# A change to a kernel

A Trainium2 kernel in raw Bass. Each change is traced through the code before it is run; then its result is given, and at the end why.

## The inputs

From the reference program:

~~~python
D_MODEL = 1024
BATCH = 1
SEQ = 256
DEPTH = 1
GRID_W = 64
CTX_LEN = 256
N_MIXERS = 2
N_A_LAYERS = (DEPTH + N_MIXERS - 1) // N_MIXERS
N_B_LAYERS = DEPTH // N_MIXERS
EPS = 1e-6
HG_EXPAND = 128
HG_HEADS = D_MODEL // HG_EXPAND
HG_DK = HG_EXPAND
HG_DV = D_MODEL // HG_HEADS
HG_F = HG_HEADS * HG_DK
CHUNK = 64
D_RNN = D_MODEL
LRU_BLOCKS = 4
LRU_BW = D_RNN // LRU_BLOCKS
LRU_CONV_W = 4
LRU_C = 8.0
D_FF = 2816
FFN_CONV_W = 3
RET_HEADS = 4
RET_DK = 128
RET_DV = 256
RET_CHUNK = 128
SWA_HEADS = 8
SWA_KV_HEADS = 2
SWA_DH = 64
WINDOW = 128
D_FF_2 = 4 * D_MODEL
RET_QK = RET_HEADS * RET_DK
RET_V = RET_HEADS * RET_DV
SWA_Q = SWA_HEADS * SWA_DH
SWA_KV = SWA_KV_HEADS * SWA_DH
IN_SPLITS = (RET_QK, RET_QK, RET_V, RET_V, SWA_Q, SWA_KV, SWA_KV, D_MODEL, D_MODEL)
D_IN = sum(IN_SPLITS)
SPLIT_IDX = tuple(int(i) for i in np.cumsum(IN_SPLITS)[:-1])
_drawn_inputs = setup_inputs
def setup_inputs(seed=0):
    out = dict(first_inputs(seed))
    for name, value in second_inputs(seed + 1).items():
        if name != "x":
            out[name + "_2"] = value
    return out
def setup_inputs(seed=0):
    import zlib
    import numpy as np
    out = dict(_drawn_inputs(seed))
    spreads = {}
    factors = {'hg_lb_logits': 8.0,
     'hg_gnorm': 2.758,
     'ffn_conv_b': 2.94,
     'sinks_2': 3.299,
     'post_mix_norm_2': 3.718,
     'pre_mlp_norm_2': 12.264,
     'post_mlp_norm_2': 15.99}
    for name, (base, spread) in spreads.items():
        noise = np.random.default_rng([zlib.crc32(name.encode()), seed]).standard_normal(out[name].shape)
        drawn = base * np.exp(spread * noise) if base else spread * noise
        out[name] = __import__('jax').numpy.asarray(drawn.astype(out[name].dtype))
    for name, factor in factors.items():
        out[name] = (out[name] * factor).astype(out[name].dtype)
    return out
~~~

## The kernel

This version passes the check below. Parts that the changes do not touch are left out, as marked.

~~~python
from contextlib import ExitStack
import numpy as np
import concourse.bass as bass
from concourse import mybir
F32 = mybir.dt.float32
F32R = mybir.dt.float32r
I32 = mybir.dt.int32
ACT = mybir.ActivationFunctionType
ALU = mybir.AluOpType
AX = mybir.AxisListType.X
P = 128
D = 1024
KT = D // P
T = 256
TC = 2 * T
EPS = 1e-6
RING = 4
# ... lines 18 to 23 stand in the diff
NCH = T // CH
D_FF = 2816
JF = D_FF // P
R_HEADS = 4
R_DV = 256
S_HEADS = 8
S_DH = 64
D_FF2 = 4096
JM = D_FF2 // P
# ... lines 33 to 41 left out
N_MLP = N_MOUT + KT
N_ALL = N_MLP + 2 * JM
T_QS, T_KS, T_VS, T_QR, T_KR, T_VR, T_GR, T_GS, T_GT = 0, 4, 5, 6, 10, 14, 22, 30, 38
# ... lines 45 to 51 left out
N_PAR = _at
CON = {"ident": 0, "ones": P, "scan": 2 * P, "decay": 2 * P + 2 * TC, "dist": 2 * P + 2 * TC + 3 * P * R_HEADS}
N_CON = CON["dist"] + 3 * P
ARENA = 14080
FAR = 1e30
def constants():
# ... lines 58 to 67 left out
    for h in range(R_HEADS):
        lg = np.log(np.float32(1.0) - np.exp2(np.float32(-5.0 - h)))
        d0 = np.where(i >= j, np.exp(lg * np.maximum(i - j, 0)), 0.0)
        at = CON["decay"] + 3 * P * h
# ... lines 72 to 76 left out
    prev = np.where(k > q, q + P - k, FAR)
# ... lines 78 to 85 left out
HIGH_BANKS = (4, 5, 6, 7)
# ... lines 87 to 95 left out
class Chunk:
    def __init__(self, base, m=0, i=0, per=0):
        assert per % RING == 0
        self.n = i * per + (base + m)
        self.slot = (base + m) % RING
        self.round = i * (per // RING) + (base + m) // RING
        self.least = base + m
def build(nc, tok_in, cc_in, ada_in, stream_in, par_in, con_in, msk_in, sink_in, out):
    ctx = ExitStack()
    with ctx:
# ... lines 106 to 108 left out
        def S(name):
            if name not in sems:
                sems[name] = ctx.enter_context(nc.semaphore(name))
            return sems[name]
        raw = [sb(f"raw{i}", D) for i in range(RING)]
        w_hi = [sb(f"w_hi{i}", D, F32R) for i in range(RING)]
        w_lo = [sb(f"w_lo{i}", D, F32R) for i in range(RING)]
        con = sb("con", N_CON)
        msk = sb("msk", 4 * CH, I32)
        par = sb("par", N_PAR)
        sink = sb("sink", S_HEADS)
        cc = sb("cc", 2 * KT)
        xres = sb("xres", KT * T)
        tok = sb("tok", KT * TC)
        wide = sb("wide", KT * TC)
        h_hi = sb("h_hi", KT * TC, F32R)
        h_lo = sb("h_lo", KT * TC, F32R)
# ... lines 126 to 129 left out
        psum = [ctx.enter_context(nc.psum_tensor(f"bank{i}", [P, 512], F32)) for i in range(8)]
        ident = con[:, 0:P]
        ones = con[:, P:2 * P]
        scan_mask = [con[:, CON["scan"] + d * TC:CON["scan"] + (d + 1) * TC] for d in range(2)]
        dist = con[:, CON["dist"]:CON["dist"] + 3 * P]
        used = [0]
        def part(cols):
            used[0] += cols
            assert used[0] <= ARENA
            return arena[:, used[0] - cols:used[0]]
        def p1(name, k=0, n=1):
            return par[:, bass.ds(k + PAR[name], n)]
# ... lines 142 to 146 left out
        cs = tiny(2 * KT)
# ... lines 148 to 150 left out
        lb_m = tiny(16)
        lb_d = tiny(32)
        mod = tiny(ADA)
        mod_c = tiny(ADA_FIRST)
        gain_l = tiny(KT)
        gain_c = tiny(KT)
        gain_2 = tiny(KT)
        sink_neg = tiny(S_HEADS)
        s_max = [tiny(2) for _ in range(2)]
        s_neg = [tiny(2) for _ in range(2)]
        s_sum = [tiny(2) for _ in range(2)]
        s_sink = [tiny(2) for _ in range(2)]
        s_den = [tiny(2) for _ in range(2)]
        v_mean = tiny(8)
        rstd = part(TC)
# ... lines 166 to 175 stand in the diff
        sc_T = part(8 * CH)
        v_cur = part(4 * P)
        o_sq = part(T)
# ... lines 179 to 184 stand in the diff
        u_f = [part(T) for _ in range(2)]
        m_relu = [part(T) for _ in range(2)]
        used[0] = TC
        s_q = part(4 * T)
        s_k = part(T)
        s_v = part(T)
        r_q = part(4 * T)
        r_k = part(4 * T)
        r_v = part(8 * T)
        gate_r = part(8 * T)
# ... lines 195 to 210 left out
        def gate_dst(t):
            dst, k = (silu_g, t - T_GR) if t < T_GS else (gate_s, t - T_GS) if t < T_GT else (gate_r, t - T_GT)
# ... lines 213 to 215 left out
        e_qe = wide[:, 512:1024]
        e_ke = wide[:, 1024:1536]
        e_qd = wide[:, 1536:2048]
        e_kd = wide[:, 2048:3072]
        v_T = [wide[:, 3072:3584], wide[:, 3584:4096]]
        def kv_at(d, s):
            c = s - 1 if d == 0 else NCH - s
            col = 0 if s == 0 else {(0, 1): 1, (0, 3): 2, (1, 2): 3, (0, 2): 1, (1, 1): 2, (1, 3): 3}[d, s]
            return psum[6 + (d if s == 0 else c % 2)][:, col * P:(col + 1) * P]
        v_all = tok
# ... lines 226 to 232 stand in the diff
        def lo(dve, c):
            if c.least >= N_ALL:
                return
            dve.wait_ge(S("split_hi"), c.n + 1)
            dve.tensor_tensor(w_lo[c.slot][:, :], raw[c.slot][:, :], w_hi[c.slot][:, :].bitcast(F32),
                              ALU.subtract).then_inc(S("split_lo"), 1)
        def three(pe, dst, w, cols, a_hi, a_lo, start, stop):
            hi_w, lo_w = w_hi[w][:, cols], w_lo[w][:, cols]
            pe.matmul(dst, hi_w, a_hi, start=start, stop=False, skip_group_check=True)
            pe.matmul(dst, hi_w, a_lo, start=False, stop=False, skip_group_check=True)
            return pe.matmul(dst, lo_w, a_hi, start=False, stop=stop, skip_group_check=True)
        def column_tile(pe, c, dst, width, n_tok, input_tiles=None, halfway=None):
            pe.wait_ge(S("split_lo"), c.n + 1)
            for k in range(KT):
                if input_tiles is not None:
                    pe.wait_ge(S("h_lo"), input_tiles + k + 1)
                last = three(pe, dst, c.slot, slice(k * P, k * P + P), h_hi[:, k * width:k * width + n_tok],
# ... lines 250 to 252 left out
            last.then_inc(S("multiplied"), 1)
        def row_tile(pe, c, banks, a_hi, a_lo, first, stop):
            pe.wait_ge(S("split_lo"), c.n + 1)
            for m in range(KT):
                last = three(pe, psum[banks[m // 2]][:, (m % 2) * T:(m % 2) * T + T], c.slot,
# ... lines 258 to 261 left out
        def by_tile(x, n=KT):
            return x.rearrange("p (k t) -> p k t", k=n)
        def over_tiles(x, n=KT):
            return x.rearrange("p (o t) -> p o t", o=1).broadcast_to([P, n, x.shape[1]])
        def norm_sum(pe, k, bank=7):
            for m in range(KT):
                pe.wait_ge(S("norm_squares"), k * KT + m + 1)
                last = pe.matmul(psum[bank][:, 0:T], ones, wide[:, m * T:m * T + T], start=m == 0, stop=m == KT - 1)
            last.then_inc(S("norm_summed"), 1)
        def norm_mean(dve, k, bank=7):
# ... lines 272 to 292 left out
        def split_h_hi(act, q, shift=None):
            for m in range(KT):
                act.wait_ge(S("h_full"), (q - 1) * KT + m + 1)
                x, dst = normed[:, m * T:m * T + T], h_hi[:, m * T:m * T + T]
# ... lines 297 to 300 left out
        def norm_input(dve, k, q, gain, shift=None):
            dve.wait_ge(S("norm_rstd"), k + 1)
            behind = 2
            for m in range(KT + behind):
# ... lines 305 to 307 left out
                if m >= behind:
                    t = m - behind
                    x, dst = normed[:, t * T:t * T + T], h_lo[:, t * T:t * T + T]
                    high = h_hi[:, t * T:t * T + T].bitcast(F32)
                    dve.wait_ge(S("h_hi"), q * KT + t + 1)
                    if shift is None:
                        dve.tensor_tensor(dst, x, high, ALU.subtract).then_inc(S("h_lo"), 1)
                    else:
                        dve.scalar_tensor_tensor(dst, x, shift(t), high, ALU.add, ALU.subtract).then_inc(S("h_lo"), 1)
        def add_product(dve, gain, n_done, banks):
            dve.wait_ge(S("multiplied"), n_done)
            for m in range(KT):
                x = xres[:, m * T:m * T + T]
                dve.scalar_tensor_tensor(x, psum[banks[m // 2]][:, (m % 2) * T:(m % 2) * T + T], gain(m), x,
                                         ALU.mult, ALU.add).then_inc(S("residual"), 1)
        def add_normed_product(dve, k, gain, count, banks):
            dve.wait_ge(S("norm_rstd"), k + 1)
            for m in range(KT + 1):
                if m < KT:
                    dve.scalar_tensor_tensor(normed[:, m * T:m * T + T], psum[banks[m // 2]][:, (m % 2) * T:(m % 2) * T + T],
                                             gain(m), rstd[:, 0:T], ALU.mult, ALU.mult).then_inc(S("product_normed"), 1)
                if m >= 1:
                    dve.wait_ge(S("product_normed"), count * KT + m)
                    x = xres[:, (m - 1) * T:m * T]
                    dve.tensor_tensor(x, x, normed[:, (m - 1) * T:m * T], ALU.add).then_inc(S("residual"), 1)
        block = ctx.enter_context(nc.Block())
        @block.sync
        def _(sp):
            def load(src, row, slot):
# ... lines 337 to 353 stand in the diff
                sp.dma_start(out[:, x], xres[:, x]).then_inc(S("stored"), 16)
# ... lines 355 to 389 stand in the diff
                if h >= 1:
                    act.wait_ge(S("multiplied"), h)
# ... lines 392 to 397 stand in the diff
                log_exp_tables(act)
                act.wait_ge(S("f"), h * 2 + 2)
                act.activation(f_buf, f_buf, ACT.Ln).then_inc(S("log_f"), 1)
            def exps(h, old):
                act.wait_ge(S("scanned"), h * 2 + 2)
                if old:
                    act.wait_ge(S("k_d"), h)
# ... lines 405 to 407 left out
                for d in range(2):
                    total = d * TC + (TC - 1 if d == 0 else T)
                    act.activation(e_kd[:, d * TC + T:(d + 1) * TC], b_buf[:, d * TC + T:(d + 1) * TC], ACT.Exp,
                                   scale=-1.0, bias=b_buf[:, total:total + 1]).then_inc(S("e_kc"), 1)
                act.wait_ge(S("d1"), h * 2 + 2)
                act.activation(e_qe, d1, ACT.Exp).then_inc(S("e_qe"), 1)
                act.activation(e_ke, d1, ACT.Exp, scale=-1.0).then_inc(S("e_ke"), 1)
                act.wait_ge(S("d3"), h * 2 + 2)
                x = e_kd.rearrange("p (d t) -> p d t", d=2)[:, :, 0:T]
                act.activation(x, x, ACT.Exp).then_inc(S("e_kd"), 1)
            def out_squares(h):
                act.wait_ge(S("o"), h + 1)
                act.activation(o_sq, psum[5][:, T:2 * T], ACT.Square).then_inc(S("o_squares"), 1)
# ... lines 421 to 590 left out
            def mlp_tile(t, p, s, n_done, has_old):
# ... lines 592 to 596 left out
                act.activation(y_hi[:, s * T:s * T + T], u_f[p], ACT.Copy).then_inc(S("m_hi"), 1)
# ... lines 598 to 603 left out
            with act.Fori(0, (JM - MLP_PEEL) // 4 - 1) as i:
                for u in range(4):
# ... lines 606 to 608 left out
                    hi(act, Chunk(mlp_first(MLP_PEEL), 2 * u + 1 + AHEAD, i, 8))
            for j in range(JM - 4, JM):
                hi(act, Chunk(mlp_first(j), AHEAD))
                mlp_tile(j - 1, (j - 1) % 2, (j - 1) % 4, mlp_first(j - 1) + 1, True)
                hi(act, Chunk(mlp_first(j), 1 + AHEAD))
            mlp_tile(JM - 1, (JM - 1) % 2, (JM - 1) % 4, mlp_first(JM - 1) + 1, True)
            square_banks(act, N_ALL, LOW_BANKS)
# ... lines 616 to 639 stand in the diff
                        pe.wait_ge(S("v_T"), h - 1)
                    column_tile(pe, Chunk(N_V, h), psum[h % 2][:, :], TC, TC, input_tiles=0 if h == 0 else None)
                if h >= 1:
                    pe.wait_ge(S("v_T"), h)
                    if h >= 3:
                        pe.wait_ge(S("v"), h - 2)
                    for b in range(4):
# ... lines 647 to 652 stand in the diff
            def turn(p, part_, bank):
# ... lines 654 to 660 stand in the diff
                    behind, ahead = (HALF, 0) if d == 0 else (0, HALF)
                    for c in range(NCH):
# ... lines 663 to 672 stand in the diff
                pe.wait_ge(S("k_dT"), h * 2 + 2)
                pe.wait_ge(S("v_cur"), h + 1)
                for d in range(2):
# ... lines 676 to 679 left out
                    for s in range(1, NCH):
                        c = s - 1 if d == 0 else NCH - s
                        rows = slice(CH * (c % 2), CH * (c % 2) + CH)
                        x = (2 * d + c // 2) * P
                        last = pe.matmul(kv_at(d, s), k_dT[rows, x:x + P], v_cur[rows, (c // 2) * P:(c // 2 + 1) * P],
                                         start=True, stop=True, skip_group_check=True)
                last.then_inc(S("kv"), 1)
            def outputs(h, p):
                pe.wait_ge(S("masked"), h * 2 + 2)
                pe.wait_ge(S("state"), h * 8 + 8)
                for c in range(NCH):
                    dst = psum[5][:, T + c * CH:T + (c + 1) * CH]
                    for d in range(2):
# ... lines 693 to 696 left out
                        last = pe.matmul(dst, state[:, (4 * d + pos) * P:(4 * d + pos + 1) * P],
# ... lines 698 to 744 left out
            pe.wait_ge(S("k_d"), HEADS)
# ... lines 746 to 750 left out
            turn(1, 1, 3)
            out_row(4)
            key_values(HEADS - 1)
# ... lines 754 to 759 stand in the diff
            def ffn_up(j, p, c, has_old, first=False):
# ... lines 761 to 766 stand in the diff
                row_tile(pe, c, LOW_BANKS, y_hi[:, s * T:s * T + T], y_lo[:, s * T:s * T + T], first, last)
            for j in range(FFN_PEEL):
                c = ffn_first(j)
# ... lines 770 to 772 left out
            with pe.Fori(0, (JF - FFN_PEEL) // 4) as i:
# ... lines 774 to 782 left out
            def turn_values(t):
# ... lines 784 to 787 left out
                for b in range(2):
                    last = pe.transpose(psum[4 + v % 2][:, b * P:b * P + P], v_tmp[v % 2][:, b * P:b * P + P], ident)
                last.then_inc(S("v2_turned"), 1)
            def swa_scores(e):
                g, x = e // 4, (e % 4) * T
                rows = slice(S_DH * g, S_DH * g + S_DH)
# ... lines 794 to 797 left out
                dst = psum[5 + e % 2]
                pe.matmul(dst[:, 0:P], s_q[rows, x:x + P], s_k[rows, 0:P], start=True, stop=True, skip_group_check=True)
                pe.matmul(dst[:, P:3 * P], s_q[rows, x + P:x + T], s_k[rows, 0:T], start=True, stop=True,
                          skip_group_check=True).then_inc(S("s_scores"), 1)
            def turn_probs(e):
# ... lines 803 to 805 left out
                for b in range(3):
                    last = pe.transpose(psum[7][:, b * P:b * P + P], s_p[e % 2][:, b * P:b * P + P], ident)
# ... lines 808 to 819 left out
            def ret_scores(r):
                dst = psum[5 + r % 2]
# ... lines 822 to 900 left out
            with pe.Fori(0, (JM - MLP_PEEL) // 4) as i:
# ... lines 902 to 904 left out
                    mlp_down(i * 4 + (j - 2), (j - 2) % 4, Chunk(mlp_first(MLP_PEEL), 2 * u + 1, i, 8), False, False)
            for t in range(JM - 2, JM):
                mlp_down(t, t % 4, Chunk(N_ALL - JM + t), False, t == JM - 1)
# ... lines 908 to 921 stand in the diff
            dve.wait_ge(S("lb_exp"), 1)
            dve.tensor_tensor(lb_m, lb_d[:, 0:16], lb_d[:, 16:32], ALU.add).then_inc(S("lb_sum"), 1)
            dve.wait_ge(S("lb_sum"), 1)
            dve.reciprocal(lb_m, lb_m).then_inc(S("lb_r"), 1)
            dve.wait_ge(S("lb_r"), 1)
            dve.tensor_tensor(lb, lb_d[:, 0:16], lb_m, ALU.mult).then_inc(S("lb"), 1)
# ... lines 928 to 971 stand in the diff
                return x.rearrange("p (c t) -> p c t", c=NCH)
            def distances(h):
                dve.wait_ge(S("scanned"), h * 2 + 2)
                for d in range(2):
                    b = chunks(b_buf[:, d * TC:d * TC + T])
                    at = CH // 2 if d == 0 else CH - 1 - CH // 2
                    dve.tensor_tensor(chunks(d1[:, d * T:(d + 1) * T]), b, b[:, :, at:at + 1].broadcast_to([P, NCH, CH]),
                                      ALU.subtract).then_inc(S("d1"), 1)
                for d in range(2):
                    b = chunks(b_buf[:, d * TC:d * TC + T])
                    at = CH - 1 if d == 0 else 0
                    dve.tensor_tensor(chunks(e_kd[:, d * TC:d * TC + T]), b[:, :, at:at + 1].broadcast_to([P, NCH, CH]), b,
                                      ALU.subtract).then_inc(S("d3"), 1)
# ... lines 985 to 987 left out
            def scale_qk(h, p):
                dve.wait_ge(S("qg"), h + 1)
                q = over_tiles(qg[p][:, 0:T], 2)
# ... lines 991 to 1002 stand in the diff
            def out_gated(h, p):
                dve.wait_ge(S("o_rstd"), h + 1)
                dve.tensor_tensor(o_n, psum[5][:, T:2 * T], o_rs, ALU.mult).then_inc(S("o_n"), 1)
                dve.wait_ge(S("o_n"), h + 1)
                dve.scalar_tensor_tensor(y_f, o_n, p1("gnorm"), qg[p][:, T:2 * T], ALU.mult, ALU.mult).then_inc(S("y_full"), 1)
            def out_lo(h):
                dve.wait_ge(S("y_hi"), h + 1)
                dve.tensor_tensor(y_lo[:, bass.ds(h * T, T)], y_f, y_hi[:, bass.ds(h * T, T)].bitcast(F32),
                                  ALU.subtract).then_inc(S("y_lo"), 1)
            def forget(h):
                for d in range(2):
                    dve.wait_ge(S("f_sigmoid"), h * 2 + (d + 1))
                    x = f_buf[:, d * TC:(d + 1) * TC]
                    dve.tensor_scalar(x, x, lb_om[:, bass.ds(h + d * HEADS, 1)], lb[:, bass.ds(h + d * HEADS, 1)],
                                      ALU.mult, ALU.add).then_inc(S("f"), 1)
            def values_and_mask(h, old):
# ... lines 1019 to 1021 left out
                dve.tensor_copy(v_cur, v_all[:, bass.ds(h * 512, 512)]).then_inc(S("v_cur"), 1)
                for odd in range(2):
                    rows = slice(CH * odd, CH * odd + CH)
                    dst = sc_T.rearrange("p (n q t) -> p n q t", q=2, t=CH)[rows, :, odd, :]
                    dve.copy_predicated(dst, by_tile(msk[rows, :], 4), by_tile(psum[5][rows, 0:T], 4)).then_inc(S("masked"), 1)
            def states(h):
                dve.wait_ge(S("kv"), h + 1)
                for s in range(NCH):
                    for d in range(2):
                        dst = state[:, (4 * d + s) * P:(4 * d + s + 1) * P]
# ... lines 1032 to 1040 left out
            def scan(h):
                dve.wait_ge(S("log_f"), h + 1)
                dve.tensor_tensor_scan(b_buf[:, 0:TC], scan_mask[0], f_buf[:, 0:TC], 0.0, ALU.mult, ALU.add).then_inc(S("scanned"), 1)
                dve.tensor_tensor_scan(b_buf[:, TC:2 * TC][:, ::-1], scan_mask[1], f_buf[:, TC:2 * TC][:, ::-1], 0.0,
                                       ALU.mult, ALU.add).then_inc(S("scanned"), 1)
            def head(h, u, at, prev, prev2):
# ... lines 1047 to 1054 left out
                lo(dve, at(1 + AHEAD))
# ... lines 1056 to 1058 left out
                if prev:
                    values_and_mask(h - 1, prev2)
                if prev2:
                    out_lo(h - 2)
                lo(dve, at(2 + AHEAD))
# ... lines 1064 to 1071 stand in the diff
                for u in range(2):
                    head(i * 2 + (2 + u), u, lambda m: Chunk(N_HEAD + 8, 4 * u + m, i, 8), True, True)
            silu_qg(HEADS - 1, 1)
            scan(HEADS - 1)
            distances(HEADS - 1)
            lo(dve, Chunk(N_HOUT, 2))
            scale_qk(HEADS - 1, 1)
            lo(dve, Chunk(N_HOUT, 3))
            lo(dve, Chunk(N_HOUT, 4))
# ... lines 1081 to 1084 left out
            lo(dve, Chunk(N_HOUT, 6))
            out_lo(HEADS - 2)
            lo(dve, Chunk(N_HOUT, 7))
            states(HEADS - 1)
            lo(dve, Chunk(N_FFN))
            lo(dve, Chunk(N_FFN, 1))
            out_mean(HEADS - 1, psum[3][:, 0:T])
# ... lines 1092 to 1097 stand in the diff
            def ffn_tile(t, p, s):
                for half in range(2):
                    z = psum[4 + 2 * half + p]
                    x = conv[p][half]
                    dve.wait_ge(S("conv_mid"), t * 2 + (1 + half))
                    dve.scalar_tensor_tensor(x[:, 1:T], z[:, 0:T - 1], p1("conv_w", t + half * JF), x[:, 1:T],
                                             ALU.mult, ALU.add).then_inc(S("conv_left"), 1)
                for half in range(2):
# ... lines 1106 to 1108 left out
                    dve.scalar_tensor_tensor(x[:, 0:T - 1], z[:, 1:T], p1("conv_w", t + (4 * JF + half * JF)), x[:, 0:T - 1],
                                             ALU.mult, ALU.add).then_inc(S("conv"), 1)
# ... lines 1111 to 1114 left out
                dve.tensor_tensor(y_lo[:, s * T:s * T + T], u_f[p], y_hi[:, s * T:s * T + T].bitcast(F32),
                                  ALU.subtract).then_inc(S("u_lo"), 1)
# ... lines 1117 to 1289 left out
def _columns(w):
    n = w.shape[1]
    return w.reshape(KT, P, n // P, P).transpose(2, 1, 0, 3).reshape(n // P, P, D)
def _rows(w):
    return w.reshape(-1, P, D)
def _vec(v):
    return v.reshape(-1, P).T
def _tiles(x):
    return x.T.reshape(KT, P, -1).transpose(1, 0, 2)
def kernel(**inputs):
    import concourse.bacc as bacc
    from concourse.bass_utils import run_bass_kernel_spmd as run
    a = {k: np.asarray(v) for k, v in inputs.items()}
# ... lines 1303 to 1309 stand in the diff
    down = _rows(a["ffn_w_down"][0])
    ffn = []
    for j in range(JF + 2):
# ... lines 1313 to 1315 left out
    edges = np.cumsum([0, 512, 512, 1024, 1024, 512, 128, 128, D, D])
    r_q, r_k, r_v, r_g, s_q, s_k, s_v, g_r, g_s = (w2[:, i:j] for i, j in zip(edges[:-1], edges[1:]))
    s_q = s_q.reshape(D, 2, 4, S_DH).transpose(0, 2, 1, 3).reshape(D, 512)
# ... lines 1319 to 1327 left out
    par = np.concatenate([_vec(v) for v in (
# ... lines 1329 to 1331 left out
    con, msk = constants()
# ... lines 1333 to 1341 left out
~~~

## The check

Each version is built for the chip and then run in the instruction-level simulator with its race detector on. The run must end, and the outputs must be finite and agree with the reference within bounds. A version can fail by a data race, a semaphore race, a deadlock, NaN or inf, wrong values, a read of memory that it has not written, or a refusal by the build. The simulator fills memory that was never written with NaN and refuses most reads of bytes that still belong to an earlier tile.

## Change 1, to the kernel above

~~~diff
--- before.py
+++ after.py
@@ -18,6 +18,7 @@
 AHEAD = 2
 ADA = 6 * KT
 ADA_FIRST = 2 * KT
+GROUPS = 3
 HEADS = 8
 CH = 64
 HALF = CH // 2
@@ -166,10 +167,10 @@
         f_buf = part(2 * TC)
         b_buf = part(2 * TC)
         k_buf = part(2 * TC)
-        q_e = [part(2 * T) for _ in range(2)]
+        q_e = part(2 * T)
         q_d = [part(2 * T) for _ in range(2)]
-        k_e = [part(2 * T) for _ in range(2)]
-        k_d = [part(2 * TC) for _ in range(2)]
+        k_e = part(2 * T)
+        k_d = part(2 * TC)
         qg = [part(2 * T) for _ in range(2)]
         k_dT = part(8 * P)
         state = part(8 * P)
@@ -179,6 +180,14 @@
         o_rs = part(T)
         o_n = part(T)
         y_f = part(T)
+        gate2_sum = part(D)
+        gate2_raw = part(D)
+        used[0] = TC
+        mod_sum = [part(D) for _ in range(GROUPS)]
+        mod_raw = [part(D) for _ in range(2 * GROUPS)]
+        assert used[0] <= 9728
+        mod_rows = mod_raw[0]
+        mod_rows2 = mod_raw[1]
         used[0] = TC
         conv = [[part(T) for _ in range(2)] for _ in range(2)]
         f_silu = [part(T) for _ in range(2)]
@@ -226,7 +235,7 @@
         def hi(act, c):
             if c.least >= N_ALL:
                 return
-            act.wait_ge(S(f"loaded{c.slot}"), c.round * 16 + 16 * (ADA // RING + 1))
+            act.wait_ge(S(f"loaded{c.slot}"), c.round * 16 + 16 * (ADA_FIRST // RING + 1))
             if c.least >= RING:
                 act.wait_ge(S("multiplied"), c.n - (RING - 1))
             act.activation(w_hi[c.slot][:, :], raw[c.slot][:, :], ACT.Copy).then_inc(S("split_hi"), 1)
@@ -337,17 +346,39 @@
                 sp.dma_start(raw[slot][:, :], src[bass.ds(row, P), :]).then_inc(S(f"loaded{slot}"), 16)
             for a in range(RING):
                 load(ada_in, a * P, a)
-            with sp.Fori(1, ADA // RING) as i:
+            with sp.Fori(1, ADA_FIRST // RING) as i:
                 for u in range(RING):
                     sp.wait_ge(S("ada_done"), i * RING + (u + 1 - RING))
                     load(ada_in, i * (RING * P) + u * P, u)
             for n in range(RING):
-                sp.wait_ge(S("ada_done"), ADA - RING + 1 + n)
+                sp.wait_ge(S("ada_done"), ADA_FIRST - RING + 1 + n)
                 load(stream_in, n * P, n)
-            with sp.Fori(1, N_ALL // RING) as i:
+            for h in range(HEADS):
+                for g in range(GROUPS):
+                    n = GROUPS * h + g
+                    slot = n % (2 * GROUPS)
+                    if h >= 2:
+                        sp.wait_ge(S("mod_summed"), n - 2 * GROUPS + 1)
+                    elif slot < 2:
+                        sp.wait_ge(S("mod_turned"), 2)
+                    sp.dma_start(mod_raw[slot], ada_in[(ADA_FIRST + n) * P:(ADA_FIRST + n + 1) * P, :]).then_inc(
+                        S(f"mod_loaded{slot}"), 16)
+                sp.wait_ge(S("split_lo"), h + 1)
+                load(stream_in, (RING + h) * P, (RING + h) % RING)
+            gate2_row = (ADA_FIRST + GROUPS * KT) * P
+            def load_stream(i):
                 for u in range(RING):
                     sp.wait_ge(S("split_lo"), i * RING + (u + 1 - RING))
                     load(stream_in, i * (RING * P) + u * P, u)
+            i_head = (RING + HEADS) // RING
+            sp.dma_start(gate2_raw, ada_in[gate2_row:gate2_row + P, :]).then_inc(S("gate2_in"), 16)
+            load_stream(i_head)
+            with sp.Fori(1, HEADS) as h:
+                sp.wait_ge(S("gate2_summed"), h)
+                sp.dma_start(gate2_raw, ada_in[bass.ds(h * P + gate2_row, P), :]).then_inc(S("gate2_in"), 16)
+                load_stream(h + i_head)
+            with sp.Fori(i_head + HEADS, N_ALL // RING) as i:
+                load_stream(i)
             for half in range(2):
                 x = slice(half * 4 * T, half * 4 * T + 4 * T)
                 sp.wait_ge(S("residual"), 4 * KT + 4 * half + 4)
@@ -355,35 +386,42 @@
             sp.wait_ge(S("stored"), 32)
         @block.scalar
         def _(act):
-            act.dma_start(cc[:, :], cc_in).then_inc(S("small_in"), 16)
-            act.dma_start(par[:, :], par_in).then_inc(S("small_in"), 16)
-            act.dma_start(con[:, :], con_in).then_inc(S("con_in"), 16)
-            act.dma_start(tok[:, :], tok_in).then_inc(S("tok_in"), 16)
-            act.dma_start(by_tile(xres[:, :]), by_tile(tok_in)[:, :, 0:T]).then_inc(S("xres_in"), 16)
-            act.dma_start(msk[:, :], msk_in).then_inc(S("late_in"), 16)
-            act.dma_start(sink[:, :], sink_in.partition_broadcast(P)).then_inc(S("late_in"), 16)
+            act.dma_start(cc[:, :], cc_in).then_inc(S("cc_in"), 16)
+            act.dma_start(con[:, 0:2 * P], con_in[:, 0:2 * P]).then_inc(S("con_in"), 16)
+            for b in range(4):
+                x = slice(b * 2 * TC, (b + 1) * 2 * TC)
+                act.dma_start(tok[:, x], tok_in[:, x]).then_inc(S(f"tok_in{b}"), 16)
+            act.dma_start(par[:, :], par_in).then_inc(S("par_in"), 16)
             log_exp_tables(act)
-            act.wait_ge(S("small_in"), 32)
+            act.wait_ge(S("cc_in"), 16)
             act.activation(cs_e, cc[:, :], ACT.Exp, scale=-1.0).then_inc(S("cs_exp"), 1)
+            for b in range(4):
+                x = slice(b * 2 * TC, (b + 1) * 2 * TC)
+                act.wait_ge(S(f"tok_in{b}"), 16)
+                act.activation(wide[:, x], tok[:, x], ACT.Square).then_inc(S("tok_squares"), 1)
             act.wait_ge(S("lb_diff"), 1)
             act.activation(lb_d, lb_d, ACT.Exp).then_inc(S("lb_exp"), 1)
-            act.wait_ge(S("tok_in"), 16)
-            act.activation(wide[:, :], tok[:, :], ACT.Square).then_inc(S("tok_squares"), 1)
             act.wait_ge(S("tok_mean"), 1)
             act.activation(rstd, rstd, ACT.Ln).then_inc(S("tok_log"), 1)
             act.wait_ge(S("tok_log"), 1)
             act.activation(rstd, rstd, ACT.Exp, scale=-0.5).then_inc(S("tok_rstd"), 1)
-            act.wait_ge(S("gains"), 1)
+            for a, rows in enumerate((mod_rows, mod_rows2)):
+                act.wait_ge(S("ada_done"), (a + 1) * KT)
+                for b in range(2):
+                    act.activation(rows[0:2, b * 512:b * 512 + 512], psum[4 + 2 * a + b][0:2, :],
+                                   ACT.Copy).then_inc(S("mod_rows"), 1)
+            act.wait_ge(S("mod_first"), 1)
+            act.wait_ge(S("tok_normed"), 1)
             for k in range(KT):
-                x = tok[:, k * TC + T:(k + 1) * TC]
-                last = act.activation(x, x, ACT.Identity, scale=gain_c[:, k:k + 1], bias=mod_c[:, k:k + 1])
-            last.then_inc(S("ctx_modulated"), 1)
-            act.wait_ge(S("lat_modulated"), 1)
-            act.wait_ge(S("ctx_modulated"), 1)
-            for k in range(KT):
-                act.activation(h_hi[:, k * TC:(k + 1) * TC], tok[:, k * TC:(k + 1) * TC], ACT.Copy).then_inc(S("h_hi"), 1)
-            for n in range(AHEAD):
-                hi(act, Chunk(n))
+                for at, gain, shift in ((k * TC, gain_l, mod), (k * TC + T, gain_c, mod_c)):
+                    last = act.activation(h_hi[:, at:at + T], tok[:, at:at + T], ACT.Identity, scale=gain[:, k:k + 1],
+                                          bias=shift[:, k:k + 1])
+                last.then_inc(S("h_hi"), 1)
+                if k < AHEAD:
+                    hi(act, Chunk(k))
+            act.dma_start(con[:, 2 * P:N_CON], con_in[:, 2 * P:N_CON]).then_inc(S("con_late_in"), 16)
+            act.dma_start(msk[:, :], msk_in).then_inc(S("late_in"), 16)
+            act.dma_start(sink[:, :], sink_in.partition_broadcast(P)).then_inc(S("late_in"), 16)
             for h in range(HEADS + 1):
                 if h < HEADS:
                     hi(act, Chunk(N_V, h + AHEAD))
@@ -392,6 +430,7 @@
                     if h >= 3:
                         act.wait_ge(S("v_turned"), h - 2)
                     act.activation(v_T[(h - 1) % 2], psum[(h - 1) % 2][:, :], ACT.Copy).then_inc(S("v_T"), 1)
+            act.dma_start(by_tile(xres[:, :]), by_tile(tok_in)[:, :, 0:T]).then_inc(S("xres_in"), 16)
             def silu_parts(h, n_done):
                 act.wait_ge(S("multiplied"), n_done)
                 act.activation(qg_s, psum[2][:, :], ACT.Sigmoid).then_inc(S("qg_sigmoid"), 1)
@@ -616,24 +655,30 @@
             norm_rstd(act, 5)
         @block.tensor
         def _(pe):
+            pe.wait_ge(S("cs"), 1)
             pe.wait_ge(S("con_in"), 16)
-            pe.wait_ge(S("tok_squares"), 1)
-            for k in range(KT):
-                last = pe.matmul(psum[1][:, :], ones, wide[:, k * TC:(k + 1) * TC], start=k == 0, stop=k == KT - 1)
-            last.then_inc(S("tok_summed"), 1)
-            pe.wait_ge(S("cs"), 1)
-            def ada(bank, col, slot, rounds):
+            def ada(k, group, slot, rounds, first, last):
                 pe.wait_ge(S(f"loaded{slot}"), rounds * 16 + 16)
-                for k in range(KT):
-                    last = pe.matmul(psum[bank][:, bass.ds(col, 2)], raw[slot][:, k * P:k * P + P],
-                                     cs[:, 2 * k:2 * k + 2], start=k == 0, stop=k == KT - 1, skip_group_check=True)
-                last.then_inc(S("ada_done"), 1)
-            with pe.Fori(0, ADA_FIRST // RING) as i:
-                for u in range(RING):
-                    ada(0, i * (2 * RING) + 2 * u, u, i)
-            with pe.Fori(ADA_FIRST // RING, ADA // RING) as i:
-                for u in range(RING):
-                    ada(2, i * (2 * RING) + (2 * u - 2 * ADA_FIRST), u, i)
+                for b in range(2):
+                    done = pe.matmul(psum[4 + 2 * group + b][0:2, :], cs[:, 2 * k:2 * k + 2], raw[slot][:, b * 512:b * 512 + 512],
+                                     start=first, stop=last, skip_group_check=True)
+                done.then_inc(S("ada_done"), 1)
+            def turn_rows(rows, group):
+                pe.wait_ge(S("mod_rows"), 2 * group + 2)
+                for m in range(KT):
+                    last = pe.transpose(psum[2 * group][:, 2 * m:2 * m + 2], rows[0:2, m * P:m * P + P], ident[0:2, 0:2])
+                last.then_inc(S("mod_turned"), 1)
+            for a in range(ADA_FIRST):
+                ada(a % KT, a // KT, a % RING, a // RING, a % KT == 0, a % KT == KT - 1)
+                if a < 4:
+                    pe.wait_ge(S("tok_squares"), a + 1)
+                    for k in range(2 * a, 2 * a + 2):
+                        last = pe.matmul(psum[1][:, :], ones, wide[:, k * TC:(k + 1) * TC], start=k == 0, stop=k == KT - 1)
+                    if a == 3:
+                        last.then_inc(S("tok_summed"), 1)
+                if a == KT + 1:
+                    turn_rows(mod_rows, 0)
+            turn_rows(mod_rows2, 1)
             for h in range(HEADS + 1):
                 if h < HEADS:
                     if h >= 2:
@@ -647,6 +692,15 @@
                         last = pe.transpose(psum[3 + (h - 1) % 2][:, b * P:b * P + P],
                                             v_T[(h - 1) % 2][:, b * P:b * P + P], ident)
                     last.then_inc(S("v_turned"), 1)
+            def mod_columns(total, dst, col):
+                for m in range(KT):
+                    last = pe.matmul(dst[:, col + m:col + m + 1], total[:, m * P:m * P + P], ones[:, 0:1], start=True, stop=True,
+                                     skip_group_check=True)
+                return last
+            pe.wait_ge(S("mod_summed"), GROUPS * KT)
+            for g in range(GROUPS):
+                last = mod_columns(mod_sum[g], psum[2], g * KT)
+            last.then_inc(S("mod_columns"), 1)
             def out_sum(h, dst):
                 pe.wait_ge(S("o_squares"), h + 1)
                 pe.matmul(dst, ones, o_sq, start=True, stop=True, skip_group_check=True).then_inc(S("o_summed"), 1)
@@ -654,7 +708,7 @@
                 for d in range(2):
                     for b in range(2):
                         at = d * TC + part_ * T + b * P
-                        last = pe.transpose(psum[bank][:, (2 * d + b) * P:(2 * d + b + 1) * P], k_d[p][:, at:at + P], ident)
+                        last = pe.transpose(psum[bank][:, (2 * d + b) * P:(2 * d + b + 1) * P], k_d[:, at:at + P], ident)
                 last.then_inc(S("k_turned"), 1)
             def chunk_scores(p):
                 for d in range(2):
@@ -663,10 +717,10 @@
                         x = d * T + c * CH
                         y = (2 * d + c // 2) * CH
                         row = CH * (c % 2)
-                        pe.matmul(psum[5][row:row + CH, y + behind:y + behind + HALF], k_e[p][:, x:x + CH],
-                                  q_e[p][:, x + behind:x + behind + HALF], start=True, stop=True, skip_group_check=True)
+                        pe.matmul(psum[5][row:row + CH, y + behind:y + behind + HALF], k_e[:, x:x + CH],
+                                  q_e[:, x + behind:x + behind + HALF], start=True, stop=True, skip_group_check=True)
                         last = pe.matmul(psum[5][row + ahead:row + ahead + HALF, y + ahead:y + ahead + HALF],
-                                         k_e[p][:, x + ahead:x + ahead + HALF], q_e[p][:, x + ahead:x + ahead + HALF],
+                                         k_e[:, x + ahead:x + ahead + HALF], q_e[:, x + ahead:x + ahead + HALF],
                                          start=True, stop=True, skip_group_check=True)
                 last.then_inc(S("scores"), 1)
             def key_values(h):
@@ -754,6 +808,8 @@
             out_row(5)
             outputs(HEADS - 1, 1)
             out_row(6)
+            pe.wait_ge(S("gate2_summed"), HEADS)
+            mod_columns(gate2_sum, psum[6], 0).then_inc(S("gate2_columns"), 1)
             out_sum(HEADS - 1, psum[3][:, 0:T])
             out_row(7)
             norm_sum(pe, 0)
@@ -761,6 +817,8 @@
                 if has_old:
                     pe.wait_ge(S("conv"), j * 2 - 2)
                 column_tile(pe, c[0], psum[4 + p][:, 0:T], T, T, input_tiles=KT if first else None)
+                if first:
+                    pe.wait_ge(S("mod_gate2"), 1)
                 column_tile(pe, c[1], psum[6 + p][:, 0:T], T, T)
             def ffn_down(t, s, c, first, last):
                 pe.wait_ge(S("u_lo"), t + 1)
@@ -908,14 +966,14 @@
             norm_sum(pe, 5)
         @block.vector
         def _(dve):
-            dve.wait_ge(S("small_in"), 32)
-            dve.tensor_tensor(lb_m, p1("lb0", 0, 16), p1("lb1", 0, 16), ALU.max).then_inc(S("lb_max"), 1)
             dve.wait_ge(S("cs_exp"), 1)
             dve.tensor_scalar(cs_e, cs_e, 1.0, None, ALU.add).then_inc(S("cs_1"), 1)
             dve.wait_ge(S("cs_1"), 1)
             dve.reciprocal(cs_e, cs_e).then_inc(S("cs_r"), 1)
             dve.wait_ge(S("cs_r"), 1)
             dve.tensor_tensor(cs, cc[:, :], cs_e, ALU.mult).then_inc(S("cs"), 1)
+            dve.wait_ge(S("par_in"), 16)
+            dve.tensor_tensor(lb_m, p1("lb0", 0, 16), p1("lb1", 0, 16), ALU.max).then_inc(S("lb_max"), 1)
             dve.wait_ge(S("lb_max"), 1)
             dve.tensor_tensor(lb_d[:, 0:16], p1("lb0", 0, 16), lb_m, ALU.subtract)
             dve.tensor_tensor(lb_d[:, 16:32], p1("lb1", 0, 16), lb_m, ALU.subtract).then_inc(S("lb_diff"), 1)
@@ -928,44 +986,61 @@
             dve.wait_ge(S("lb"), 1)
             dve.tensor_scalar(lb_om, lb, -1.0, 1.0, ALU.mult, ALU.add).then_inc(S("lb_om"), 1)
             dve.memset(sc_T, 0.0)
-            dve.memset(psum[5][:, 0:T], 0.0).then_inc(S("scores_cleared"), 1)
             dve.wait_ge(S("tok_summed"), 1)
             dve.tensor_scalar(rstd, psum[1][:, :], 1.0 / D, EPS, ALU.mult, ALU.add).then_inc(S("tok_mean"), 1)
             dve.wait_ge(S("tok_rstd"), 1)
             dve.tensor_tensor(by_tile(tok[:, :]), by_tile(tok[:, :]), over_tiles(rstd), ALU.mult).then_inc(S("tok_normed"), 1)
-            dve.wait_ge(S("ada_done"), ADA_FIRST)
-            ps0 = psum[0][:, 0:2 * ADA_FIRST].rearrange("p (a w) -> p a w", w=2)
-            dve.tensor_tensor(mod[:, 0:ADA_FIRST], ps0[:, :, 0], p1("b_ada", 0, ADA_FIRST), ALU.add)
-            dve.tensor_tensor(mod_c, ps0[:, :, 1], p1("b_ada", 0, ADA_FIRST), ALU.add).then_inc(S("mod_first"), 1)
+            scales, shifts = (psum[b][:, 0:2 * KT].rearrange("p (m w) -> p m w", w=2) for b in (0, 2))
+            dve.wait_ge(S("mod_turned"), 1)
+            for w, scale in ((0, mod), (1, mod_c)):
+                dve.tensor_tensor(scale[:, KT:2 * KT], scales[:, :, w], p1("b_ada", KT, KT), ALU.add).then_inc(S("scale_first"), 1)
+            dve.wait_ge(S("scale_first"), 2)
+            for gain, scale in ((gain_l, mod), (gain_c, mod_c)):
+                dve.scalar_tensor_tensor(gain, scale[:, KT:2 * KT], 1.0, p1("norm1", 0, KT), ALU.add, ALU.mult)
+            dve.wait_ge(S("mod_turned"), 2)
+            for w, shift in ((0, mod), (1, mod_c)):
+                last = dve.tensor_tensor(shift[:, 0:KT], shifts[:, :, w], p1("b_ada", 0, KT), ALU.add)
+            last.then_inc(S("mod_first"), 1)
             dve.wait_ge(S("mod_first"), 1)
-            dve.scalar_tensor_tensor(gain_l, mod[:, KT:2 * KT], 1.0, p1("norm1", 0, KT), ALU.add, ALU.mult)
-            dve.scalar_tensor_tensor(gain_c, mod_c[:, KT:2 * KT], 1.0, p1("norm1", 0, KT), ALU.add,
-                                     ALU.mult).then_inc(S("gains"), 1)
-            dve.wait_ge(S("gains"), 1)
             dve.wait_ge(S("tok_normed"), 1)
-            for k in range(KT):
-                x = tok[:, k * TC:k * TC + T]
-                last = dve.tensor_scalar(x, x, gain_l[:, k:k + 1], mod[:, k:k + 1], ALU.mult, ALU.add)
-            last.then_inc(S("lat_modulated"), 1)
-            for k in range(KT):
-                dve.wait_ge(S("h_hi"), k + 1)
-                dve.tensor_tensor(h_lo[:, k * TC:(k + 1) * TC], tok[:, k * TC:(k + 1) * TC],
-                                  h_hi[:, k * TC:(k + 1) * TC].bitcast(F32), ALU.subtract).then_inc(S("h_lo"), 1)
-            dve.wait_ge(S("ada_done"), ADA)
-            ps2 = psum[2][:, 0:2 * (ADA - ADA_FIRST)].rearrange("p (a w) -> p a w", w=2)
-            dve.tensor_tensor(mod[:, ADA_FIRST:ADA], ps2[:, :, 0], p1("b_ada", ADA_FIRST, ADA - ADA_FIRST),
-                              ALU.add).then_inc(S("mod_late"), 1)
-            dve.wait_ge(S("mod_late"), 1)
-            dve.scalar_tensor_tensor(gain_2, mod[:, 4 * KT:5 * KT], 1.0, p1("norm2", 0, KT), ALU.add,
-                                     ALU.mult).then_inc(S("gain_2"), 1)
-            for n in range(AHEAD):
-                lo(dve, Chunk(n))
+            for k in range(KT + 1):
+                if k < KT:
+                    dve.wait_ge(S("h_hi"), k + 1)
+                    for at, gain, shift in ((k * TC, gain_l, mod), (k * TC + T, gain_c, mod_c)):
+                        last = dve.tensor_scalar(tok[:, at:at + T], tok[:, at:at + T], gain[:, k:k + 1], shift[:, k:k + 1],
+                                                 ALU.mult, ALU.add)
+                    last.then_inc(S("modulated"), 1)
+                if k >= 1:
+                    dve.wait_ge(S("modulated"), k)
+                    x = slice((k - 1) * TC, k * TC)
+                    dve.tensor_tensor(h_lo[:, x], tok[:, x], h_hi[:, x].bitcast(F32), ALU.subtract).then_inc(S("h_lo"), 1)
+                if k < AHEAD:
+                    lo(dve, Chunk(k))
+            def mod_row(k, dst, src, first):
+                c_k = cs[:, bass.ds(2 * k, 1)]
+                if first:
+                    return dve.tensor_scalar(dst, src, c_k, None, ALU.mult)
+                return dve.scalar_tensor_tensor(dst, src, c_k, dst, ALU.mult, ALU.add)
             for h in range(HEADS + 1):
                 if h < HEADS:
                     lo(dve, Chunk(N_V, h + AHEAD))
                 if h >= 1:
                     dve.wait_ge(S("v_turned"), h)
                     dve.tensor_copy(v_all[:, (h - 1) * 512:h * 512], psum[3 + (h - 1) % 2][:, :]).then_inc(S("v"), 1)
+                for g in range(GROUPS if h < HEADS else 0):
+                    n = GROUPS * h + g
+                    slot = n % (2 * GROUPS)
+                    dve.wait_ge(S(f"mod_loaded{slot}"), 16 * (h // 2 + 1))
+                    if h >= 1:
+                        dve.wait_ge(S("mod_summed"), n - GROUPS + 1)
+                    mod_row(h, mod_sum[g], mod_raw[slot], h == 0).then_inc(S("mod_summed"), 1)
+            dve.memset(psum[5][:, 0:T], 0.0).then_inc(S("scores_cleared"), 1)
+            late = slice(ADA_FIRST, ADA_FIRST + GROUPS * KT)
+            dve.wait_ge(S("mod_columns"), 1)
+            dve.tensor_tensor(mod[:, late], psum[2][:, 0:GROUPS * KT], p1("b_ada", ADA_FIRST, GROUPS * KT),
+                              ALU.add).then_inc(S("mod_late"), 1)
+            dve.wait_ge(S("mod_late"), 1)
+            dve.scalar_tensor_tensor(gain_2, mod[:, 4 * KT:5 * KT], 1.0, p1("norm2", 0, KT), ALU.add, ALU.mult)
             def split2(x):
                 return x.rearrange("p (d t) -> p d t", d=2)
             def chunks(x):
@@ -991,12 +1066,12 @@
                 dve.wait_ge(S("e_qd"), h + 1)
                 dve.tensor_tensor(split2(q_d[p]), split2(e_qd), q, ALU.mult)
                 dve.wait_ge(S("e_qe"), h + 1)
-                dve.tensor_tensor(split2(q_e[p]), split2(e_qe), q, ALU.mult)
+                dve.tensor_tensor(split2(q_e), split2(e_qe), q, ALU.mult)
                 dve.wait_ge(S("e_ke"), h + 1)
                 dve.wait_ge(S("k"), h + 1)
-                dve.tensor_tensor(split2(k_e[p]), split2(e_ke), split2(k_buf)[:, :, 0:T], ALU.mult)
+                dve.tensor_tensor(split2(k_e), split2(e_ke), split2(k_buf)[:, :, 0:T], ALU.mult)
                 dve.wait_ge(S("e_kd"), h + 1)
-                dve.tensor_tensor(k_d[p], e_kd, k_buf, ALU.mult).then_inc(S("k_d"), 1)
+                dve.tensor_tensor(k_d, e_kd, k_buf, ALU.mult).then_inc(S("k_d"), 1)
             def out_mean(h, total):
                 dve.wait_ge(S("o_summed"), h + 1)
                 dve.tensor_scalar(o_rs, total, 1.0 / P, EPS, ALU.mult, ALU.add).then_inc(S("o_mean"), 1)
@@ -1064,8 +1139,12 @@
                 if prev:
                     states(h - 1)
                 lo(dve, at(3 + AHEAD))
+                dve.wait_ge(S("gate2_in"), h * 16 + 16)
+                if prev:
+                    dve.wait_ge(S("gate2_summed"), h)
+                mod_row(h, gate2_sum, gate2_raw, not prev).then_inc(S("gate2_summed"), 1)
             dve.wait_ge(S("late_in"), 32)
-            dve.wait_ge(S("con_in"), 16)
+            dve.wait_ge(S("con_late_in"), 16)
             for h in range(2):
                 head(h, h, lambda m: Chunk(N_HEAD, 4 * h + m), h >= 1, False)
             with dve.Fori(0, (HEADS - 2) // 2) as i:
@@ -1092,6 +1171,8 @@
             out_gated(HEADS - 1, 1)
             out_lo(HEADS - 1)
             dve.wait_ge(S("xres_in"), 16)
+            dve.wait_ge(S("gate2_columns"), 1)
+            dve.tensor_tensor(mod[:, 5 * KT:ADA], psum[6][:, 0:KT], p1("b_ada", 5 * KT, KT), ALU.add).then_inc(S("mod_gate2"), 1)
             add_product(dve, lambda m: mod[:, 2 * KT + m:2 * KT + m + 1], N_FFN, HOUT_BANKS)
             norm_mean(dve, 0)
             norm_input(dve, 0, 1, lambda m: gain_2[:, m:m + 1], lambda m: mod[:, 3 * KT + m:3 * KT + m + 1])
@@ -1303,7 +1384,8 @@
     x, ctx = _tiles(a["x"][0]), _tiles(a["ctx"][0])
     tok = np.concatenate([x, ctx], axis=2).reshape(P, KT * TC)
     cc = np.stack([_vec(a["c"][0]), _vec(a["c_ctx"])], axis=2).reshape(P, 2 * KT)
-    ada = _columns(a["w_ada"][0])
+    w = a["w_ada"][0].reshape(KT, P, 6, D)
+    ada = np.concatenate([w[:, :, 1], w[:, :, 0], w[:, :, 2:5].transpose(0, 2, 1, 3).reshape(GROUPS * KT, P, D), w[:, :, 5]])
     hg = _columns(a["hg_w_in"][0]).reshape(5, HEADS, P, D)
     heads = np.stack([hg[1], hg[2], hg[0], hg[4]], axis=1).reshape(4 * HEADS, P, D)
     up = _columns(a["ffn_w_up"][0]).reshape(2, JF, P, D)
~~~

### Trace

1. Hunks in order.
 - `GROUPS = 3`.
 - `q_e`, `k_e`, `k_d` become single buffers. New arena parts: `gate2_sum`, `gate2_raw`, and `mod_sum`/`mod_raw` laid over the arena from `TC`.
 - `hi`: the load base becomes `ADA_FIRST // RING + 1`.
 - SP: 16 ada loads, 24 `mod_raw` loads mixed with stream chunks 4 to 11, then 8 `gate2_raw` loads among stream groups 3 to 10.
 - ACT: split input DMAs, `tok_in{b}`, `mod_rows` evacuation of banks 4 to 7, modulation straight into `h_hi`, late DMAs.
 - PE: `ada` with `cs` stationary, `turn_rows` into banks 0 and 2, `mod_columns` into bank 2 and later bank 6.
 - DVE: new first modulation, `mod_row` sums, later `scores_cleared`, `mod_gate2`.
 - Host: a row-blocked `ada`.

2. Space and aliasing, in columns. `rstd` ends at 512. f/b/k_buf reach 3584, q_e 4096, q_d 5120, k_e 5632, k_d 6656, qg 7680, k_dT 8704, state 9728, sc_T 10240, v_cur 10752, o_sq 11008, and o_rs/o_n/y_f 11776. The two gate2 parts end at 13824, below 14080. The overlay is 512 + 9·1024 = 9728, which meets its assert and stops where `sc_T` begins, so the early `memset(sc_T)` is untouched.

3. Load counts. Slot 0 takes ada blocks 0, 4, 8, 12, four loads or 64. Chunk 0 is the fifth, and `hi` waits for 16·5 = 80. In the loop, chunk 4+h waits `split_lo` h+1, the release of chunk h. `i_head` = 12//4 = 3, so `load_stream(3)` begins at chunk 12. The Fori covers groups 4 to 10 and the last loop starts at 11. Nothing is skipped or repeated.

4. First ada. Out [2, 512] = `cs[:, 2k:2k+2]`.T @ raw, with K=128 and one bank per half. Group 0 fills banks 4 and 5, group 1 fills 6 and 7, and the token sum holds bank 1, so no open groups share a bank. ACT waits `ada_done` 8, then 16, and copies two 2-row pieces after each, four in all. `turn_rows` waits `mod_rows` 2, then 4.
 Can PE at a=9 block ACT? ACT first needs `tok_mean`, which needs `tok_summed`, issued at a=3. SP needs only `ada_done`. No cycle appears.
 Squares: block b covers tiles 2b and 2b+1, as does PE's wait a+1.

5. Bank reuse. DVE reads scales from bank 0 and shifts from bank 2. PE's first V tile writes bank 0 only after `h_lo` ≥ 1, which DVE raises after both reads. Banks 3 and 4 serve the V turns; ACT's read of bank 4 finished before `mod_rows` 2. The bank-5 memset follows `mod_turned`, itself after ACT's reads, so the stale ada rows are cleared in columns 0 to 255.

6. Modulation. ACT reads normalised `tok` after `tok_normed` and `mod_first`. DVE overwrites tile k only after `h_hi` k+1, then subtracts tile k-1 after `modulated` k. `gain_l` has no increment of its own, but `mod_first` comes from a later instruction on the strict-FIFO Vector queue, and DVE itself waits `mod_first`. DVE's `lo(Chunk(0))` needs `split_hi` 1, which ACT issues right after h_hi tile 0; chunk 1 goes the same way.

7. mod loads. Slots 0 and 1 first hold `mod_rows`; SP waits `mod_turned` 2 for them. At h=2, n=6 reuses slot 0 and waits `mod_summed` 1, which is n=0's sum. At h=7, g=2, n=23 uses slot 5 and waits 18, the sum of n=17. DVE waits 16·(h//2+1): 16 for h=0 and 1, 64 for h=6 and 7. One load per slot is in flight, so no count mixes two.
 Deadlock? SP at h waits for DVE trip h-2, which needs chunk h, loaded at SP trip h-4 or earlier. It moves.

8. Is the overlay dead before head buffers are written? `mod_sum` lies on f/b/k_buf. PE reads it in `mod_columns`, ahead of head-0 tiles in program order, and head work that fills f_buf rests on `multiplied`. The Trainium skill's tensor page says matmuls complete in program order. `mod_raw` is last read by DVE, and PE waits `mod_summed` 24 before going on, which covers ACT's write of `k_dT`; DVE's own writes come after its wait for `mod_columns`, which PE raises after that wait.

9. Bank 2 after `mod_columns`: can head 0's q/gate tile, read by `silu_parts` as `psum[2]`, overwrite before DVE reads? The host order puts two forget blocks first (chunks 8, 9), then q as chunk 10. DVE's `lo` of chunks 8 and 9 occurs in the V loop, but chunk 10's comes in `head(0)`, after DVE has waited `mod_late`. `column_tile` waits `split_lo` 11, which closes it. The forget tiles' bank stands in left-out lines; `silu_parts` ties bank 2 to qg.

10. Single buffers, the sharpest change: can `scale_qk(h)` overwrite `k_d` while PE still reads h-1? The tail runs silu_qg, scan, distances, scale_qk for 7, and later `states(7)`. As `head(7)` holds `values_and_mask(6)` and `states(6)`, `scale_qk(7)` comes after them on DVE. `states(h)` waits `kv` h+1, and `key_values(h)` waits `k_dT` 2h+2, made from both turns, so all `k_d` reads are over.
 For `q_e`/`k_e`, `values_and_mask` reads the bank-5 scores; its wait is in left-out lines 1019 to 1021. The visible `outputs` order (`masked`) shows only that masking precedes outputs; likely the left-out wait makes the scores precede masking. The second copy was therefore not carrying overlap across `scale_qk`. `q_d`, read later by outputs, stays double.

11. gate2. `head(h)` waits `gate2_in` 16h+16; SP reloads after `gate2_summed` h. Before that wait SP has loaded through chunk 4h+11, while `head(h-1)` needs up to 8+4(h-1)+5 = 4h+9. No deadlock. Eight sums meet PE's wait of `HEADS`. `cs[:, bass.ds(2 * k, 1)]` takes a loop expression like `lb_om`'s slice.

12. Bank 6 for gate2: last-head `kv` values sit there, but `outputs(HEADS - 1)` waits every `state`, so DVE's reads have ended. `ffn_up` waits `mod_gate2` before its first bank-6 tile, and DVE reaches that read before `add_product`. `norm_sum` uses bank 7.

13. Host and values. Blocks are scale, shift, then k·3+g, then gate2 at 40, matching n = 3h+g and `gate2_row`. Summing `cs·raw` over k and then over partitions with `ones` gives the same product. `mod[:, 16:40]` receives columns g·8+m.

14. Split inputs. DVE waits `par_in`; ACT's later `par` use follows `mod_first`. The scan mask has `con_late_in`; `late_in` 32 counts msk and sink; `xres_in` is awaited before `add_product`.

15. No fault is found. The riskiest access is `scale_qk` writing the single `k_d`, closed by `states` waiting on `kv` one head earlier. What remains is left-out lines in the head order. A pass is expected.

Verdict before the run: it passes the check (chance of passing: 86 in 100).

### Result

The version passed the check.

## Why change 1 passed

A near version failed with a data race:

~~~text
PsumBankConflict: PSUM bank conflict (core 0): PE WRITE(bank0) and the earlier DVE READ(bank0) both use PSUM bank 0, partitions 0-31, and nothing orders them: the earlier instruction is DVE instruction #15 and engine PE is only synchronized with DVE instructions through #12.
Prior Instruction I-6368 : DVE TensorTensor out=[dt.float32@small_set+168:[[512, 128], [1, 8]]] in=[dt.float32@bank0_set+1:[[512, 128], [2, 8]], dt.float32@par_set+24:[[313, 128], [1, 8]]] op=AluOpType.add  update:S[scale_first]++1
[cut]
~~~

From that version to this one:

~~~diff
--- before.py
+++ after.py
@@ -667,6 +667,5 @@
                 pe.wait_ge(S("mod_rows"), 2 * group + 2)
                 for m in range(KT):
-                    col = 2 * (group * KT + m)
-                    last = pe.transpose(psum[0][:, col:col + 2], rows[0:2, m * P:m * P + P], ident[0:2, 0:2])
+                    last = pe.transpose(psum[2 * group][:, 2 * m:2 * m + 2], rows[0:2, m * P:m * P + P], ident[0:2, 0:2])
                 last.then_inc(S("mod_turned"), 1)
             for a in range(ADA_FIRST):
@@ -992,8 +991,8 @@
             dve.wait_ge(S("tok_rstd"), 1)
             dve.tensor_tensor(by_tile(tok[:, :]), by_tile(tok[:, :]), over_tiles(rstd), ALU.mult).then_inc(S("tok_normed"), 1)
-            ps0 = psum[0][:, 0:2 * ADA_FIRST].rearrange("p (g m w) -> p g m w", g=2, w=2)
+            scales, shifts = (psum[b][:, 0:2 * KT].rearrange("p (m w) -> p m w", w=2) for b in (0, 2))
             dve.wait_ge(S("mod_turned"), 1)
             for w, scale in ((0, mod), (1, mod_c)):
-                dve.tensor_tensor(scale[:, KT:2 * KT], ps0[:, 0, :, w], p1("b_ada", KT, KT), ALU.add).then_inc(S("scale_first"), 1)
+                dve.tensor_tensor(scale[:, KT:2 * KT], scales[:, :, w], p1("b_ada", KT, KT), ALU.add).then_inc(S("scale_first"), 1)
             dve.wait_ge(S("scale_first"), 2)
             for gain, scale in ((gain_l, mod), (gain_c, mod_c)):
@@ -1001,5 +1000,5 @@
             dve.wait_ge(S("mod_turned"), 2)
             for w, shift in ((0, mod), (1, mod_c)):
-                last = dve.tensor_tensor(shift[:, 0:KT], ps0[:, 1, :, w], p1("b_ada", 0, KT), ALU.add)
+                last = dve.tensor_tensor(shift[:, 0:KT], shifts[:, :, w], p1("b_ada", 0, KT), ALU.add)
             last.then_inc(S("mod_first"), 1)
             dve.wait_ge(S("mod_first"), 1)
~~~

The place most easily broken is the handover of the first modulation from PE to DVE. `turn_rows(mod_rows2, 1)` waits only on `mod_rows` 4, which ACT raises, so nothing holds PE back until DVE has finished the scale adds released by `mod_turned` 1.

The line that keeps this safe is `pe.transpose(psum[2 * group][:, 2 * m:2 * m + 2], ...)`. Group 1 lands in bank 2 while DVE reads `scales` in bank 0. `shifts` is read from bank 2 only after `mod_turned` 2, and the first V tile returns to bank 0 only after `h_lo` 1, which follows those reads.

The near version put both groups into `psum[0]`, group 1 at columns 16 to 31. Its message names DVE #15, reading `bank0_set+1` and updating `scale_first` (the second scale add, w = 1), against a PE write to bank 0, with PE synchronised only through #12. The PE instruction is cut off, but the printed code leaves only a group 1 transpose: the DVE read waits for group 0's through `mod_turned` 1, and the first V tile waits for `h_lo` 1, which DVE raises after that read.

The deciding rule is on the Trainium skill's PSUM page: two engines on one bank and quadrant collide even at disjoint columns, so guard by bank and quadrant, not by address. The message applies the same rule.

The trace in hindsight. Step 5 came nearest: it has scales in bank 0 and shifts in bank 2, and closes the V tile's write with `h_lo`. It never asked what orders group 1's transposes against the scale reads, the conflict the near run shows; step 15 named `scale_qk` on `k_d` as riskiest instead.

Steps 9 and 10 rested partly on left-out lines (the forget tiles' bank, the wait in `values_and_mask`), and steps 7, 9 and 11 took chunk numbers whose constants are not printed. Step 12 did not test whether `HOUT_BANKS`, also not printed, contains bank 6. The pass settles these doubts for the simulator only; a chip run is not run.

To carry over. When PE hands results to DVE in two groups through PSUM, check what orders the second group's write against DVE's reads of the first. Without a wait, the groups need different banks or quadrants, since disjoint columns of one bank still collide.
